# A change to a kernel

A Trainium2 kernel in Tile. Each change is traced through the code before it is run; then its result is given, and at the end why.

## The inputs

From the reference program:

~~~python
D_MODEL = 1024
BATCH = 1
SEQ = 512
DEPTH = 2
GRID_W = 64
CTX_LEN = 256
HEAD_DIM = 64
ROPE_BASE = 10000.0
EPS = 1e-6
NEG_INF = -1e30
Q_BLOCK = 128
NA_HEADS = 8
NA_WIN_R = 8
NA_WIN_C = 16
NA_QCB = 16
NA_KCB = 32
NA_WIDTH = NA_HEADS * HEAD_DIM
NA_SCALE = HEAD_DIM ** -0.5
MLA_HEADS = 8
MLA_Q_LORA = 384
MLA_KV_LORA = 256
MLA_NOPE = 64
MLA_ROPE = 32
MLA_V = 64
MLA_QK = MLA_NOPE + MLA_ROPE
MLA_WIDTH = MLA_HEADS * MLA_V
MLA_SCALE = MLA_QK ** -0.5
DIFF_HEADS = 4
DIFF_D = 64
DIFF_V = 2 * DIFF_D
DIFF_QK_WIDTH = DIFF_HEADS * 2 * DIFF_D
DIFF_WIDTH = DIFF_HEADS * DIFF_V
DIFF_SCALE = DIFF_D ** -0.5
N_BRANCH = 3
BRANCH_WIDTH = 512
IN_SPLITS = (NA_WIDTH, NA_WIDTH, NA_WIDTH,
             MLA_Q_LORA, MLA_KV_LORA, MLA_ROPE,
             DIFF_QK_WIDTH, DIFF_QK_WIDTH, DIFF_WIDTH,
             N_BRANCH * BRANCH_WIDTH, N_BRANCH * D_MODEL)
D_IN = sum(IN_SPLITS)
kernel_name = "hybrid_natten_mla_diffattn_prefix_dit"
~~~

The reference program's inputs, by name, type and shape:

~~~text
x: float32 [1, 512, 1024]
c: float32 [1, 1024]
ctx: float32 [1, 256, 1024]
c_ctx: float32 [1024]
norm_g: float32 [2, 1024]
w_ada: float32 [2, 1024, 3072]
b_ada: float32 [2, 3072]
w_in: float32 [2, 1024, 8352]
na_rpb: float32 [2, 8, 15, 31]
na_q_g: float32 [2, 64]
na_k_g: float32 [2, 64]
mla_cq_g: float32 [2, 384]
mla_ckv_g: float32 [2, 256]
w_uq: float32 [2, 384, 768]
w_ukv: float32 [2, 256, 1024]
mla_q_g: float32 [2, 96]
mla_k_g: float32 [2, 96]
diff_q_g: float32 [2, 64]
diff_k_g: float32 [2, 64]
diff_lq1: float32 [2, 64]
diff_lk1: float32 [2, 64]
diff_lq2: float32 [2, 64]
diff_lk2: float32 [2, 64]
diff_subln_g: float32 [2, 128]
w_br: float32 [2, 3, 512, 1024]
w_out: float32 [2, 1024, 1024]
~~~

## The kernel

This version passes the check below. Parts that the changes do not touch are left out, as marked.

~~~python
import math
from contextlib import ExitStack
import concourse.bass as bass
import concourse.tile as tile
from concourse import mybir
F32 = mybir.dt.float32
F32R = mybir.dt.float32r
AF = mybir.ActivationFunctionType
ALU = mybir.AluOpType
AX = mybir.AxisListType
P = 128
D = 1024
KT = 8
SEQ = 512
CTX = 256
NTOK = CTX + SEQ
NT = NTOK // P
DEPTH = 2
EPS = 1e-6
NA_SCALE = 64 ** -0.5
MLA_SCALE = 96 ** -0.5
DIFF_SCALE = 64 ** -0.5
NEG = -1e30
# ... lines 24 to 30 stand in the diff
C_N = 258
S_COSD, S_SIND, S_COSM, S_SINM = 0, 256, 512, 640
# ... lines 33 to 40 stand in the diff
    def __init__(self, ctx, tc, io):
        self.tc, self.nc, self.io = tc, tc.nc, io
        nc = self.nc
        self.cpool = ctx.enter_context(tc.tile_pool(name="cpool", bufs=1))
        self.lpool = ctx.enter_context(tc.tile_pool(name="lpool", bufs=2))
        self.wpool = ctx.enter_context(tc.tile_pool(name="wpool", bufs=1))
        self.ps = ctx.enter_context(tc.tile_pool(name="ps", bufs=1, space=bass.MemoryType.PSUM))
        self.dram = ctx.enter_context(tc.tile_pool(name="dram", bufs=1, space=bass.MemoryType.DRAM))
        self.nsplit = 0
        self.rowsd = {}
        self.uid = 0
        c = self.cst = self.cpool.tile([P, C_N], F32, name="cst")
        nc.sync.dma_start(c, io["cst"])
        self.ident = c[:, C_ID:C_ID + P]
        self.ones = c[:, C_ONE:C_ONE + P]
        self.nhalf = self.cpool.tile([P, 16], F32, name="nhalf")
        nc.gpsimd.memset(self.nhalf, -0.5)
        self.x1 = self.dram.tile([SEQ, D], F32, name="x1")
    def n(self, s):
        self.uid += 1
        return f"{s}_{self.uid}"
    def sc(self):
# ... lines 63 to 69 stand in the diff
        return self.ps.tile([P, 512], F32, tag="pj", bufs=self.NPJ, name=self.n("pj"))
    def mm3(self, out, a, b, first, last):
        mm = self.nc.tensor.matmul
        mm(out, a[0], b[0], start=first, stop=False)
        mm(out, a[0], b[1], start=False, stop=False)
        mm(out, a[1], b[0], start=False, stop=last)
    def split(self, hi, lo, src, he="a", le=None):
        nc = self.nc
        if he == "a":
            nc.scalar.copy(hi, src)
        elif he == "v":
            nc.vector.tensor_copy(hi, src)
        else:
            nc.gpsimd.tensor_scalar(hi, src, 1.0, 0.0, ALU.mult, ALU.add)
        (nc.gpsimd if le == "g" else nc.vector).tensor_tensor(lo, src, f(hi), ALU.subtract)
    def gsplit(self, hi, lo, src, g):
        self.nc.scalar.activation(hi, src, AF.Copy, scale=g)
        self.nc.vector.scalar_tensor_tensor(lo, src, g, f(hi), ALU.mult, ALU.subtract)
    def unit(self, src, shape, gain=None, pool=None):
# ... lines 89 to 95 stand in the diff
            for i in range(a):
                sl = slice(i * b, (i + 1) * b)
                nc.scalar.activation(w[:, 0, sl], st[:, sl], AF.Copy, scale=gain[:, i:i + 1])
                nc.vector.scalar_tensor_tensor(w[:, 1, sl], st[:, sl], gain[:, i:i + 1], f(w[:, 0, sl]), ALU.mult, ALU.subtract)
        else:
            self.nsplit += 1
            self.split(w[:, 0, :m], w[:, 1, :m], st[:, :m], "a", "g" if self.nsplit % 3 == 0 else "v")
        return [w[:, j, :m].rearrange("p (a b) -> p a b", a=a) for j in range(2)]
    def units(self, src, kstep, gain=None):
        _, k, nn = src.shape
        out = []
        for k0 in range(0, k, kstep):
            u = self.unit(src[:, k0:k0 + kstep, :], (kstep, nn), None if gain is None else gain[:, k0:k0 + kstep])
            out += [(u[0][:, i, :], u[1][:, i, :]) for i in range(kstep)]
        return out
    def rstd(self, out, ss, inv, cols):
        nc = self.nc
        nc.vector.tensor_scalar(out, ss, inv, EPS, ALU.mult, ALU.add)
        nc.gpsimd.tensor_tensor(out, out, self.nhalf[:, :cols], ALU.pow)
    def setup(self):
        nc, io = self.nc, self.io
        cc = self.cpool.tile([P, KT, 2], F32, name="cc")
        nc.sync.dma_start(cc, io["cc"])
# ... lines 119 to 128 stand in the diff
        pp = self.cpool.tile([P, PP_N], F32, name=f"pp{l}")
        nc.sync.dma_start(pp, io["pp"][l])
        g = self.cpool.tile([P, 4], F32, name=f"gg{l}")
        nc.vector.scalar_tensor_tensor(g[:, 0:1], pp[:, PP_NAQ:PP_NAQ + 1], NA_SCALE, pp[:, PP_NAK:PP_NAK + 1], ALU.mult, ALU.mult)
        nc.vector.memset(g[:, 1:2], 1.0)
# ... lines 134 to 140 stand in the diff
        r = self.lpool.tile([P, R_N], F32, tag="rows", bufs=1, name=f"rows{l}")
        nc.sync.dma_start(r, io["rp"][l])
        nc.vector.tensor_scalar(r[:, R_MK:R_MK + 32], r[:, R_MK:R_MK + 32], MLA_SCALE, None, ALU.mult)
        nc.vector.tensor_scalar(r[:, R_DK:R_DK + 64], r[:, R_DK:R_DK + 64], DIFF_SCALE, None, ALU.mult)
        lv = r[:, R_L:R_L + 256].rearrange("p (a b c) -> p a b c", a=2, b=2)
        pr = pool.tile([P, 2, 64], F32, tag="lamp", bufs=1, name=f"lamp{l}")
        nc.vector.tensor_tensor(pr, lv[:, :, 0, :], lv[:, :, 1, :], ALU.mult)
        e = self.lpool.tile([P, 2], F32, tag="lame", bufs=1, name=f"lame{l}")
        nc.vector.tensor_reduce(e, pr, AX.X, ALU.add)
        nc.scalar.activation(e, e, AF.Exp)
        nl = self.cpool.tile([P, 1], F32, name=f"nlam{l}")
        nc.vector.scalar_tensor_tensor(nl, e[:, 1:2], -Lp["lam_init"], e[:, 0:1], ALU.add, ALU.subtract)
        Lp["nlam"] = nl
        Lp["rows"] = r
    def ada_rows(self, l, ch, rows, pool, fast):
        nc, io = self.nc, self.io
        ps = self.bk() if fast else self.fl()
        w = io["w_ada"][l, ch]
# ... lines 159 to 214 stand in the diff
        nc, io = self.nc, self.io
        HL = DEPTH * 8
        E = self.dram.tile([HL, 8, 63, 8], F32, name="rpbE")
        self.biasd = self.dram.tile([HL, 3, P, 256], F32, name="rpbB")
# ... lines 219 to 231 left out
    def norm_tile(self, pool, xt):
        nc = self.nc
        junk = pool.tile([P, D], F32, tag="junk", bufs=1, name=self.n("junk"))
        ss = self.lpool.tile([P, 1], F32, tag="ssx", bufs=6, name=self.n("ssx"))
        nc.scalar.activation(junk, xt, AF.Square, accum_out=ss)
        self.rstd(ss, ss, 1.0 / D, 1)
        nc.vector.tensor_scalar(xt, xt, ss, None, ALU.mult)
    def hT_alloc(self, l):
        self.hctx = self.tc.tile_pool(name=f"hpool{l}", bufs=1, side="right")
        hpool = self.hctx.__enter__()
        self.h = [hpool.tile([P, KT, NTOK], F32R, tag=f"h{j}", name=f"h{l}_{j}") for j in range(2)]
    def make_h(self, l, pool, xn, s, ks=range(KT)):
        nc = self.nc
        A, B = self.L[l]["A"], self.L[l]["B"]
# ... lines 246 to 248 left out
        for k in ks:
            ps = self.bk() if k % 2 else self.pj()
            for t in range(ntl):
                nc.tensor.transpose(ps[:, t * P:(t + 1) * P], xn[t][:, k * P:(k + 1) * P], self.ident)
            tmp = pool.tile([P, 512], F32, tag="htmp", bufs=3, name=self.n("htmp"))[:, :w]
            hi, lo = (self.h[j][:, k, c0:c0 + w] for j in range(2))
            a, b = A[:, k, s:s + 1], B[:, k, s:s + 1]
            if k % 2:
                nc.vector.tensor_scalar(tmp, ps[:, :w], a, b, ALU.mult, ALU.add)
                self.split(hi, lo, tmp, "a", "g")
            else:
                nc.scalar.activation(tmp, ps[:, :w], AF.Identity, scale=a, bias=b)
                nc.gpsimd.tensor_scalar(hi, tmp, 1.0, 0.0, ALU.mult, ALU.add)
                nc.vector.tensor_tensor(lo, tmp, f(hi), ALU.subtract)
    def proj_tok(self, ps, ws, t):
        for k in range(KT):
            a = [self.h[j][:, k, t * P:(t + 1) * P] for j in range(2)]
            self.mm3(ps, a, ws[k], k == 0, k == KT - 1)
# ... lines 267 to 273 stand in the diff
                self.mm3(ps[:, :w], ws[k], [self.h[j][:, k, c0:c0 + w] for j in range(2)], k == 0, k == KT - 1)
            nc.scalar.activation(zs[:, c0:c0 + w], ps[:, :w], AF.Tanh, scale=0.5)
            nc.vector.scalar_tensor_tensor(zs[:, c0:c0 + w], zs[:, c0:c0 + w], 1.0, ps[:, :w], ALU.add, ALU.mult)
        return zs
    def cols(self, l):
        return ((0, 384), (384, 384)) if l == 0 else ((256, 512),)
    def proj_nd(self, l, kind, pr, pool, br):
        nc, io, Lp = self.nc, self.io, self.L[l]
        ws = self.units(io["w_qkv"][l, (0 if kind == "N" else 4) + pr], 2)
        qk = [pool.tile([P, 2, NTOK], F32R, tag="qk", name=self.n("qk")) for _ in range(2)]
        V = [pool.tile([P, 3, 256], F32R, tag="V", name=self.n("V")) for _ in range(2)]
        for tp in range(3):
            qks = []
            for t in (2 * tp, 2 * tp + 1):
                kv = l == 1 and t < 2
                o = P if kv else 0
# ... lines 290 to 306 stand in the diff
                    if t < 2:
                        nc.vector.tensor_tensor(q3, q3, br["G"][:, 2 - na:2].unsqueeze(2).to_broadcast([P, na, 2, 64]), ALU.mult)
                    else:
                        C, S = br["C"][:, t - 2], br["S"][:, t - 2]
                        t2 = pool.tile([P, 2, 2, 64], F32, tag="t2", name=self.n("t2"))
                        for x, y in ((0, 32), (32, 0)):
                            nc.gpsimd.tensor_tensor(t2[:, :, :, x:x + 32], q3[:, :, :, y:y + 32], S[:, :, x:x + 32].unsqueeze(2).to_broadcast([P, 2, 2, 32]), ALU.mult)
                        nc.vector.tensor_tensor(q3, q3, C.unsqueeze(2).to_broadcast([P, 2, 2, 64]), ALU.mult)
                        nc.vector.tensor_tensor(q3, q3, t2, ALU.add)
                qks.append(qn)
            kv = l == 1 and tp == 0
            pt = self.pj()
            for i, qn in enumerate(qks):
                for j in ((1,) if kv else (0, 1)):
                    nc.tensor.transpose(pt[:, j * 256 + i * P:j * 256 + (i + 1) * P], qn[:, j * P:(j + 1) * P], self.ident)
            c = slice(tp * 256, tp * 256 + 256)
            p3 = pt.rearrange("p (a t) -> p a t", a=2)
            if kind == "N":
                if not kv:
                    self.split(qk[0][:, 0, c], qk[1][:, 0, c], p3[:, 0])
                self.gsplit(qk[0][:, 1, c], qk[1][:, 1, c], p3[:, 1], Lp["g"][:, 0:1])
            else:
                o = 1 if kv else 0
                self.split(qk[0][:, o:, c], qk[1][:, o:, c], p3[:, o:])
        out = dict(V=V)
        out["q"] = lambda m, j, c0, w: qk[j][64 * m:64 * m + 64, 0, c0:c0 + w]
        out["k"] = lambda m, j, c0, w: qk[j][64 * m:64 * m + 64, 1, c0:c0 + w]
        if kind == "N":
            Vs = br["pool"].tile([P, 3, 256], F32R, tag="Vs", name=self.n("Vs"))
            nc.sync.dma_start(f(Vs[0:64, 0, :]), f(V[0][64:128, 2, :]))
            nc.sync.dma_start(f(Vs[0:64, 1:3, :]), f(V[1][64:128, 0:2, :]))
            nc.sync.dma_start(f(Vs[64:128, :, :]), f(V[1][0:64, :, :]))
            out["Vs"] = Vs
            out["bias"] = []
            for ty in range(3):
# ... lines 342 to 345 left out
                nc.gpsimd.tensor_tensor(bt[:, 0:2], bt[:, 0:2], bt[:, 2:3].to_broadcast([P, 2, 256]), ALU.add)
                out["bias"].append(bt)
        return out
    def vwrite(self, kind, vt, src):
        nc = self.nc
        if kind == "D":
            hi, lo, s = vt[:, 0:128], vt[:, 128:256], src
        else:
            v = vt.rearrange("p (a b) -> p a b", b=64)
            hi, lo = v[:, ::3, :], v[:, 1:3, :]
            s = src if len(src.shape) == 3 else src.rearrange("p (a b) -> p a b", b=64)
        nc.scalar.copy(hi, s)
        nc.vector.tensor_tensor(lo, s, f(hi), ALU.subtract)
    def mla_prep(self, l, pool, base):
# ... lines 360 to 366 stand in the diff
            C = pool.tile([P, 4, 32], F32, tag="mC" + nm, name=self.n("mC"))
            S = pool.tile([P, 4, 32], F32, tag="mS" + nm, name=self.n("mS"))
            g = r[:, o:o + 32]
            nc.gpsimd.tensor_tensor(C, cos, g.unsqueeze(1).to_broadcast([P, 4, 32]), ALU.mult)
            for a, b in ((0, 16), (16, 0)):
                nc.gpsimd.tensor_tensor(S[:, :, a:a + 16], sin[:, :, a:a + 16], g[:, b:b + 16].unsqueeze(1).to_broadcast([P, 4, 16]), ALU.mult)
            br["C" + nm], br["S" + nm] = C, S
        cq = self.dram.tile([NT, P, 2, 3, P], F32, name=f"cqd{l}")
        ck = self.dram.tile([NT, P, 2, 2, P], F32, name=f"ckd{l}")
        kr = pool.tile([P, NT, 32], F32, tag="kr", name=self.n("kr"))
        ssr = pool.tile([P, NT], F32, tag="ssr", name=self.n("ssr"))
        br.update(cq=cq, ck=ck, kr=kr, ssr=ssr)
        ws = self.units(io["w_ckv"][l], 2)
# ... lines 380 to 386 stand in the diff
            self.rstd(ss, ss, 1.0 / 256, 1)
            krt = kr[:, t, :]
            if t < 2:
                nc.vector.tensor_tensor(krt, ps[:, 256:288], r[:, R_MK:R_MK + 32], ALU.mult)
            else:
                t2 = pool.tile([P, 32], F32, tag="krt", name=self.n("krt"))
                C, S = br["Ck"][:, t - 2], br["Sk"][:, t - 2]
                nc.vector.tensor_tensor(krt, ps[:, 256:288], C, ALU.mult)
                nc.vector.tensor_tensor(t2[:, 0:16], ps[:, 272:288], S[:, 0:16], ALU.mult)
                nc.vector.tensor_tensor(t2[:, 16:32], ps[:, 256:272], S[:, 16:32], ALU.mult)
                nc.vector.tensor_tensor(krt, krt, t2, ALU.add)
            nc.vector.tensor_scalar(cn[:, 0:256], ps[:, 0:256], ss, None, ALU.mult)
            self.ctrans(pool, cn, ck, 2, t)
        ws = self.units(io["w_cq"][l], 2)
        for t in range(NT if l == 0 else 4):
# ... lines 402 to 408 stand in the diff
            nc.vector.tensor_scalar(cn[:, 0:384], ps[:, 0:384], ss, None, ALU.mult)
            self.ctrans(pool, cn, cq, 3, t)
        return br
    def ctrans(self, pool, cn, dst, nk, t):
        nc = self.nc
        pt = self.bk()
        for k in range(nk):
            nc.tensor.transpose(pt[:, k * P:(k + 1) * P], cn[:, k * P:(k + 1) * P], self.ident)
        v = pt[:, :nk * P].rearrange("p (k t) -> p k t", k=nk)
        ct = pool.tile([P, 2, nk, P], F32R, tag=f"c{nk}", name=self.n("ct"))
        nc.scalar.copy(ct[:, 0], v)
        nc.vector.tensor_tensor(ct[:, 1], v, f(ct[:, 0]), ALU.subtract)
        nc.sync.dma_start(dst[t], f(ct))
# ... lines 422 to 425 left out
    def proj_m(self, l, pr, pool, br):
        nc, io, Lp = self.nc, self.io, self.L[l]
        pp = Lp["pp"]
        wq = self.units(io["w_uq"][l, pr], 3, gain=pp[:, PP_CQ:PP_CQ + 3])
        wk = self.units(io["w_ukv"][l, pr], 2, gain=pp[:, PP_CKV:PP_CKV + 2])
        q, k = ([pool.tile([P, 2, NTOK], F32R, tag="qk", name=self.n("qk")) for _ in range(2)] for _ in range(2))
        V = [pool.tile([P, 3, 256], F32R, tag="V", name=self.n("V")) for _ in range(2)]
        g = Lp["g"][0:96, 1:2]
        for t in range(NT):
# ... lines 435 to 439 left out
                for i in range(3):
                    self.mm3(ps[:, 0:192], [cq[:, j, i, :] for j in range(2)], wq[i], i == 0, i == 2)
            ck = self.cload(br["pool"], br["ck"], 2, t)
# ... lines 443 to 469 stand in the diff
                else:
                    C, S = br["Cq"][:, t - 2].unsqueeze(1), br["Sq"][:, t - 2].unsqueeze(1)
                    t2 = pool.tile([P, 2, 2, 64], F32, tag="t2", name=self.n("t2"))[:, 0]
                    nc.gpsimd.tensor_tensor(t2[:, :, 0:16], x[:, :, 16:32], S[:, :, 0:16].to_broadcast([P, 2, 16]), ALU.mult)
                    nc.gpsimd.tensor_tensor(t2[:, :, 16:32], x[:, :, 0:16], S[:, :, 16:32].to_broadcast([P, 2, 16]), ALU.mult)
                    nc.gpsimd.tensor_tensor(x, x, C.to_broadcast([P, 2, 32]), ALU.mult)
                    nc.gpsimd.tensor_tensor(x, x, t2[:, :, 0:32], ALU.add)
            pt = self.pj()
            for j in range(4):
                if kv and j < 2:
                    continue
                nc.tensor.transpose(pt[0:96, j * P:(j + 1) * P], (qq if j < 2 else kn)[:, j % 2, 0:96], self.ident)
            p3 = pt[0:96].rearrange("p (a t) -> p a t", a=4)
            if not kv:
                self.split(q[0][0:96, :, tc_], q[1][0:96, :, tc_], p3[:, 0:2])
            self.gsplit(k[0][0:96, :, tc_], k[1][0:96, :, tc_], p3[:, 2:4], g)
        out = dict(V=V)
# ... lines 487 to 489 left out
    def attn(self, l, kind, pr, a, zs, pool, ud):
        for grp in (range(3) if l == 0 else (1, 2)):
            self.attn_group(l, kind, a, zs, pool, ud, grp)
    def vtile(self, a, tt, m):
        v = a["V"][tt // 3][:, tt % 3, :]
        return v[:, m * P:(m + 1) * P]
    def attn_group(self, l, kind, a, zs, pool, ud, grp):
        nc, Lp = self.nc, self.L[l]
# ... lines 498 to 503 left out
        def newpt():
            return [[pool.tile([P, 2, 256], F32R, tag="pt", name=self.n("pt")) for _ in range(2)] for _ in range(nkt // 2)]
        def trans(src, pts, j):
            for b0 in range(0, nkt, 4):
                n = min(4, nkt - b0)
                pt = self.bk()
                for i in range(n):
                    nc.tensor.transpose(pt[:, i * P:(i + 1) * P], src[:, (b0 + i) * P:(b0 + i + 1) * P], self.ident)
                for i in range(0, n, 2):
                    v = pt[:, i * P:(i + 2) * P].rearrange("p (k t) -> p k t", k=2)
                    h, lo = (pts[(b0 + i) // 2][x][:, :, j * P:(j + 1) * P] for x in range(2))
                    nc.scalar.copy(h, v)
# ... lines 516 to 521 left out
            p = pool.tile([P, 768], F32, tag="P", name=self.n("P"))[:, :nk]
# ... lines 523 to 533 left out
                nc.vector.tensor_tensor(s[:, :, 256:512], s[:, :, 256:512], a["bias"][QTYPE[qt - 2]][:, 0:2], ALU.add)
# ... lines 535 to 541 left out
            return pool.tile([P, 8], F32, tag="st", name=self.n("st"))
        full = [(0, 0, 256)] if isctx else [(0, 0, 512), (512, 512, 256)]
        if kind != "D":
            u = pool.tile([P, 256], F32, tag="ut", name=self.n("u"))
            if kind == "N" or isctx:
                pts = [newpt() for _ in range(2)]
                for j in range(2):
                    s = pair_scores(j)
                    st = newst()
# ... lines 551 to 555 left out
            else:
                for m in range(2):
                    pts = newpt()
                    for j in range(2):
                        s = self.sc()
                        scores(m, s, (2 * grp + j) * P, full)
                        st = newst()
# ... lines 563 to 566 left out
        else:
            pts = newpt()
            r0 = pool.tile([P, 2], F32, tag="r0", name=self.n("r0"))
            for j in range(2):
                st = newst()
# ... lines 572 to 595 left out
            u = pool.tile([P, 256], F32, tag="ut", name=self.n("u"))
            sq = pool.tile([P, 256], F32, tag="ut", name=self.n("dsq"))
            nc.scalar.activation(sq, o[:, 0:256], AF.Square)
            nc.vector.scalar_tensor_tensor(u, o[:, 0:256], Lp["g"][:, 2:3], zs[:, c0:c0 + 256], ALU.mult, ALU.mult)
            pn = self.bk()
            for j in range(2):
                mm(pn[:, j:j + 1], sq[:, j * P:(j + 1) * P], self.ones[:, 0:1], start=True, stop=True)
            st = newst()
            nc.vector.tensor_tensor(st[:, 0:2], r0, r0, ALU.mult)
            nc.vector.tensor_tensor(st[:, 0:2], st[:, 0:2], pn[:, 0:2], ALU.mult)
            nc.vector.tensor_scalar(st[:, 0:2], st[:, 0:2], 1.0 / P, EPS, ALU.mult, ALU.add)
            nc.gpsimd.tensor_tensor(st[:, 2:4], st[:, 0:2], self.nhalf[:, 0:2], ALU.pow)
            nc.vector.tensor_tensor(st[:, 2:4], st[:, 2:4], r0, ALU.mult)
            dg = pool.tile([P, 256], F32, tag="ut", name=self.n("dg"))
            for j in range(2):
                nc.vector.tensor_scalar(dg[:, j * P:(j + 1) * P], self.ident, st[:, 2 + j:3 + j], None, ALU.mult)
            pb = self.bk()
# ... lines 613 to 616 left out
        self.split(uh[:, 0, :], uh[:, 1, :], u, "g", "v")
        nc.sync.dma_start(ud[:, :, c0:c0 + 256], f(uh))
    def av2(self, kind, a, pts, pool, u, grp, m, nkt):
        nc = self.nc
        o = self.bk()
        ops = []
        for kt in range(nkt):
            ph = [pts[kt // 2][i][:, kt % 2, :] for i in range(2)]
            if kt < 2 or kind == "M":
# ... lines 626 to 637 left out
        tmp = pool.tile([P, 256], F32, tag="ut", name=self.n("ot"))
        mine, other = slice(64 * m, 64 * m + 64), slice(64 - 64 * m, 128 - 64 * m)
        nc.scalar.copy(tmp[mine, :], o[other, 0:256])
        nc.vector.tensor_tensor(u[mine, :], o[mine, 0:256], tmp[mine, :], ALU.add)
    def phase1(self, l):
        nc, tc, Lp = self.nc, self.tc, self.L[l]
        ud = self.dram.tile([3, 4, P, 2, NTOK], F32, name=f"ud{l}")
# ... lines 645 to 651 stand in the diff
            pool = _Pool(base, bufs)
            gms = list(range(24))
            if l == 0:
                ada = [(0, 4), (0, 5), (1, 2), (1, 0), (1, 3), (1, 1)]
            else:
                ada = [(1, 4), (1, 5)]
# ... lines 658 to 664 stand in the diff
                    kind, pr, a, zs = prev
                    self.attn(l, kind, pr, a, zs, pool, ud[BI[kind], pr])
                if it:
                    kind, pr = it[0], int(it[1])
                    if kind == "M":
# ... lines 670 to 673 left out
                if l == 0 and step == 0:
                    self.bias_gather(pool.tile([P, 512], F32, tag="th", name="zero")[:, 0:P])
                if prev:
                    for g in range(NGM[step - 1]):
# ... lines 678 to 683 left out
    def gm(self, l, i, pool):
        nc = self.nc
        ws = self.units(self.io["w_gm"][l, i], 4)
        for c0, w in self.cols(l):
            c = slice(c0, c0 + w)
            ps = self.fl()
            for k in range(KT):
                self.mm3(ps[:, :w], ws[k], [self.h[j][:, k, c] for j in range(2)], k == 0, k == KT - 1)
            th = pool.tile([P, 512], F32, tag="th", name=self.n("th"))[:, :w]
            nc.scalar.activation(th, ps[:, :w], AF.Tanh, scale=0.5)
            nc.sync.dma_start(self.th[i][:, c], th)
    def diff_tables(self, l, pool):
        nc = self.nc
        r = self.L[l]["rows"]
        G = r[:, R_DQ:R_DQ + 128].rearrange("p (a b) -> p a b", a=2)
        C = pool.tile([P, 4, 2, 64], F32, tag="dC", name=f"dC{l}")
# ... lines 700 to 706 stand in the diff
        for t in range(4):
            nc.gpsimd.tensor_tensor(C[:, t], G, cos[:, t].unsqueeze(1).to_broadcast([P, 2, 64]), ALU.mult)
            for a, b in ((0, 32), (32, 0)):
                nc.gpsimd.tensor_tensor(S[:, t, :, a:a + 32], G[:, :, b:b + 32], sin[:, t, a:a + 32].unsqueeze(1).to_broadcast([P, 2, 32]), ALU.mult)
        return dict(G=G, C=C, S=S)
    def phase2(self, l, ud):
        nc, tc, io = self.nc, self.tc, self.io
        t0 = 0 if l == 0 else 2
        with ExitStack() as es:
            pool = es.enter_context(tc.tile_pool(name=f"p2_{l}", bufs=1))
            y = [pool.tile([P, KT, NTOK], F32R, name=f"y{l}_{j}") for j in range(2)]
            with tc.tile_pool(name=f"p2u_{l}", bufs=1, side="right") as pu, tc.tile_pool(name=f"p2a_{l}", bufs=1) as pa:
                us = []
                for b in range(3):
                    for pr in range(4):
                        u = [(pu if b < 2 else pa).tile([P, NTOK], F32R, tag=f"uT{b}_{pr}_{j}", bufs=1, name=self.n("uT")) for j in range(2)]
# ... lines 723 to 725 left out
                for n in range(KT):
                    ths = []
                    wbs = []
                    for b in range(3):
                        th = pa.tile([P, NTOK], F32, tag="tht", bufs=3, name=self.n("tht"))
                        nc.sync.dma_start(th[:, t0 * P:], self.th[b * KT + n][:, t0 * P:])
                        ths.append(th)
                        wbs.append(self.units(io["w_br"][l, b, n], 4))
                    for c0, w in self.cols(l):
                        c = slice(c0, c0 + w)
                        yf = pa.tile([P, 512], F32, tag="yf", bufs=2, name=self.n("yf"))[:, :w]
                        for b in range(3):
                            pb = (self.bk, self.pj, self.fl)[b]()
                            for k in range(4):
                                self.mm3(pb[:, :w], wbs[b][k], [us[4 * b + k][j][:, c] for j in range(2)], k == 0, k == 3)
                            th = ths[b][:, c]
                            if b == 0:
                                nc.vector.scalar_tensor_tensor(yf, th, 1.0, pb[:, :w], ALU.add, ALU.mult)
                            else:
                                nc.vector.scalar_tensor_tensor(th, th, 1.0, pb[:, :w], ALU.add, ALU.mult)
                                nc.gpsimd.tensor_tensor(yf, yf, th, ALU.add)
                        self.split(y[0][:, n, c], y[1][:, n, c], yf, "a", "v")
# ... lines 748 to 755 stand in the diff
                for t in order:
                    x = pb_.tile([P, D], F32, tag=f"x{t}", name=f"xn{l}_{t}")
                    src = io["ctx"][t * P:(t + 1) * P] if t < 2 else (io["x"] if l == 0 else self.x1)[(t - 2) * P:(t - 1) * P]
                    nc.sync.dma_start(x, src)
                    xs[t] = x
                for ch in range(4):
                    ws = self.units(io["w_out"][l, ch], 2)
                    c = slice(ch * 256, ch * 256 + 256)
                    for t in order:
                        ps = (self.bk, self.pj, self.fl)[t % 3]()
                        for k in range(KT):
                            self.mm3(ps[:, 0:256], [y[j][:, k, t * P:(t + 1) * P] for j in range(2)], ws[k], k == 0, k == KT - 1)
                        tmp = pb_.tile([P, 256], F32, tag="xt", bufs=3, name=self.n("xt"))
                        nc.vector.tensor_tensor(tmp, ps[:, 0:256], gate[1 if t < 2 else 0][:, c], ALU.mult)
                        nc.gpsimd.tensor_tensor(xs[t][:, c], xs[t][:, c], tmp, ALU.add)
                for t in order:
# ... lines 772 to 781 left out
    def run(self):
        nc, tc, io = self.nc, self.tc, self.io
        with tc.tile_pool(name="start", bufs=1) as sp:
# ... lines 785 to 787 left out
            for t in range(NT):
                x = sp.tile([P, D], F32, tag=f"x{t}", name=f"x0_{t}")
                nc.sync.dma_start(x, io["ctx"][t * P:(t + 1) * P] if t < 2 else io["x"][(t - 2) * P:(t - 1) * P])
                xs.append(x)
# ... lines 792 to 804 stand in the diff
        for l in range(DEPTH):
            ud = self.phase1(l)
            self.hctx.__exit__(None, None, None)
            self.phase2(l, ud)
class _Pool:
    def __init__(self, pool, bufs):
        self.pool, self.bufs = pool, bufs
    def tile(self, shape, dt, tag, name, bufs=None):
        return self.pool.tile(shape, dt, tag=tag, name=name, bufs=self.bufs[tag] if bufs is None else bufs)
def _consts(np):
# ... lines 815 to 825 stand in the diff
    for co, so, dim in ((S_COSD, S_SIND, 64), (S_COSM, S_SINM, 32)):
        nf = dim // 4
        inv = np.float32(10000.0) ** (-np.arange(nf, dtype=np.float32) / np.float32(nf))
        ang = np.concatenate([row[:, None] * inv, col[:, None] * inv], -1).astype(np.float32)
        co_, si_ = np.cos(ang), np.sin(ang)
        for off, a, b in ((co, co_, co_), (so, -si_, si_)):
            full = np.concatenate([a, b], -1).reshape(4, P, dim).transpose(1, 0, 2)
            rope[:, off:off + 4 * dim] = full.reshape(P, 4 * dim)
    mask = np.zeros((P, 3, 256), np.float32)
    for ty, b in enumerate((0, 1, 3)):
        qc = b * 16 + np.arange(P) // 8
        kc = BAND[b] // 8 + np.arange(256) // 8
        cs = np.clip(qc - 8, 0, 48)
        inside = (kc[None] >= cs[:, None]) & (kc[None] < cs[:, None] + 16)
        mask[:, ty] = np.where(inside, 0.0, NEG)
    return c, selb, rope, mask
def _layout(np, i):
    a = {k: np.asarray(v) for k, v in i.items()}
    o = {}
    o["cst"], o["selb"], o["rope"], o["mask"] = _consts(np)
# ... lines 846 to 852 stand in the diff
    na = w[..., 0:1536].reshape(DEPTH, P, KT, 3, 4, P)
    df = w[..., 2208:3744].reshape(DEPTH, P, KT, 3, 4, P)
    o["w_qkv"] = np.concatenate([z.transpose(0, 4, 1, 2, 3, 5).reshape(DEPTH, 4, P, KT, 384) for z in (na, df)], 1)
    o["w_cq"] = w[..., 1536:1920]
    o["w_ckv"] = w[..., 1920:2208]
    o["w_z"] = w[..., 3744:5280].reshape(DEPTH, P, KT, 12, P).transpose(0, 3, 1, 2, 4)
    o["w_gm"] = w[..., 5280:8352].reshape(DEPTH, P, KT, 24, P).transpose(0, 3, 1, 2, 4)
    o["w_br"] = a["w_br"].reshape(DEPTH, 3, 4, P, KT, P).transpose(0, 1, 4, 3, 2, 5)
    o["w_out"] = kp(a["w_out"]).reshape(DEPTH, P, KT, 4, 256).transpose(0, 3, 1, 2, 4)
    o["w_uq"] = kp(a["w_uq"]).reshape(DEPTH, P, 3, 4, 192).transpose(0, 3, 1, 2, 4)
    o["w_ukv"] = kp(a["w_ukv"]).reshape(DEPTH, P, 2, 4, 256).transpose(0, 3, 1, 2, 4)
    o["rpb"] = a["na_rpb"].reshape(DEPTH * 8, 15, 31).transpose(0, 2, 1)
    pad = lambda g: np.concatenate([g, np.zeros((DEPTH, P - g.shape[-1]), np.float32)], -1)[..., None]
# ... lines 866 to 872 stand in the diff
    return {k: np.ascontiguousarray(v) for k, v in o.items()}
def kernel(**inputs):
    import numpy as _np
# ... lines 876 to 879 left out
    arrays, io = {}, {}
    for name, a in lay.items():
        arrays[f"in_{name}"] = a
        io[name] = nc.dram_tensor(f"in_{name}", a.shape, mybir.dt.from_np(a.dtype), kind="ExternalInput").ap()
    io["out"] = nc.dram_tensor("out_0", (SEQ, D), F32, kind="ExternalOutput").ap()
# ... lines 885 to 889 left out
    return _np.ascontiguousarray(out.reshape(64, 8, D).transpose(1, 0, 2).reshape(1, SEQ, D))
~~~

## The check

Each version is built for the chip and then run in the instruction-level simulator with its race detector on. The run must end, and the outputs must be finite and agree with the reference within bounds. A version can fail by a data race, a semaphore race, a deadlock, NaN or inf, wrong values, a read of memory that it has not written, or a refusal by the build. The simulator fills memory that was never written with NaN and refuses most reads of bytes that still belong to an earlier tile. Tile gives a tile its slot at its first write; tiles of one tag take their slots in the order in which the code first writes them, while other ready work may be reordered; a deadlock over slots is found when the kernel is built. The race detector takes semaphore waits and drains, with what follows from them, as order. Queue order serves between TensorE's matmuls and transposes, except in the row-tile case below; on another engine it does not order a compute instruction's write after an earlier compute instruction's read, whatever the distance. It also counts as data races, when nothing orders them, two engines on one PSUM bank and 32-partition quadrant, reads included; two matmuls from different row tiles of one tiling mode into one bank and quadrant; and two Pool instructions in which different Q7 cores both read or both write the same 16 partitions, the cores being counted from each operand's start partition. A wait on an engine's compute instruction covers its earlier compute instructions. Most reads of SBUF or PSUM bytes last written under another tensor's name are refused, padding included.

## Change 1, to the kernel above

~~~diff
--- before.py
+++ after.py
@@ -24,7 +24,7 @@
 BAND = (0, 64, 192, 256)
 QTYPE = (0, 1, 1, 2)
 OFFS = (0, -8, -16)
-NGM = (2, 1, 2, 1, 2, 2, 2, 2, 2, 2, 3, 3)
+NGM = (0, 1, 5) * 4
 C_ID = 0
 C_ONE = 128
 C_SEL = 256
@@ -33,8 +33,8 @@
 S_N = 768
 R_MQ, R_MK, R_DQ, R_DK, R_L = 0, 32, 64, 128, 192
 R_N = 448
-PP_NG, PP_NAQ, PP_NAK, PP_CKV, PP_CQ, PP_MQ, PP_MK, PP_SUB = 0, 8, 9, 10, 12, 15, 16, 17
-PP_N = 18
+PP_NG, PP_NAQ, PP_NAK, PP_CKV, PP_CQ, PP_MQ, PP_MK, PP_SUB, PP_BA = 0, 8, 9, 10, 12, 15, 16, 17, 18
+PP_N = 34
 def f(ap):
     return ap.bitcast(F32)
 class Mixer:
@@ -63,7 +63,7 @@
         return self.ps.tile([P, 1024], F32, tag="sc", bufs=self.NSC, name=self.n("sc"))
     def bk(self):
         return self.ps.tile([P, 512], F32, tag="bk", bufs=self.NBK, name=self.n("bk"))
-    NSC, NBK, NPJ, NFL = 1, 2, 3, 1
+    NSC, NBK, NPJ, NFL = 1, 2, 2, 2
     def fl(self):
         return self.ps.tile([P, 512], F32, tag="fl", bufs=self.NFL, name=self.n("fl"))
     def pj(self):
@@ -89,7 +89,7 @@
         nc = self.nc
         a, b = shape
         m = a * b
-        st = self.wpool.tile([P, 768], F32, tag="ws", bufs=2, name=self.n("ws"))
+        st = self.wpool.tile([P, 768], F32, tag="ws", bufs=3, name=self.n("ws"))
         nc.sync.dma_start(st[:, :m], src.rearrange("p a b -> p (a b)"))
         w = self.wpool.tile([P, 2, 768], F32R, tag="w", bufs=5, name=self.n("w"))
         if gain is not None:
@@ -119,10 +119,9 @@
         th = self.cpool.tile([P, KT, 2], F32, name="cth")
         nc.scalar.activation(th, cc, AF.Tanh, scale=0.5)
         nc.vector.scalar_tensor_tensor(th, th, 1.0, cc, ALU.add, ALU.mult)
-        nc.vector.tensor_scalar(th, th, 0.5, None, ALU.mult)
-        self.sT = self.cpool.tile([P, KT, 4], F32R, name="sT")
-        nc.scalar.copy(self.sT[:, :, 0:2], th)
-        nc.vector.tensor_tensor(self.sT[:, :, 2:4], th, f(self.sT[:, :, 0:2]), ALU.subtract)
+        self.sT = self.cpool.tile([P, KT, 32], F32, name="sT")
+        nc.gpsimd.memset(self.sT, 0.0)
+        nc.vector.tensor_scalar(self.sT[:, :, 0:2], th, 0.5, None, ALU.mult)
         self.L = [self.layer_params(l) for l in range(DEPTH)]
     def layer_params(self, l):
         nc, io = self.nc, self.io
@@ -134,7 +133,8 @@
         nc.vector.scalar_tensor_tensor(g[0:64, 1:2], pp[0:64, PP_MQ:PP_MQ + 1], MLA_SCALE, pp[0:64, PP_MK:PP_MK + 1], ALU.mult, ALU.mult)
         lam_init = 0.8 - 0.6 * math.exp(-0.3 * l)
         nc.vector.tensor_scalar(g[:, 2:3], pp[:, PP_SUB:PP_SUB + 1], 1.0 - lam_init, None, ALU.mult)
-        return dict(pp=pp, g=g, lam_init=lam_init)
+        A, B = (self.cpool.tile([P, KT, 2], F32, name=f"{nm}{l}") for nm in "AB")
+        return dict(pp=pp, g=g, lam_init=lam_init, A=A, B=B)
     def layer_rows(self, l, pool):
         nc, io = self.nc, self.io
         Lp = self.L[l]
@@ -159,56 +159,48 @@
         for k in range(KT):
             if fast:
                 st = pool.tile([P, 512], F32, tag="fs", bufs=16, name=self.n("fs"))
-                nc.sync.dma_start(st, w[:, k])
-                wt = pool.tile([P, 2, 512], F32R, tag="fw", bufs=4, name=self.n("fw"))
-                self.split(wt[:, 0], wt[:, 1], st, "a", "v")
-                u = (wt[:, 0], wt[:, 1])
             else:
-                u = [x[:, 0, :] for x in self.unit(w[:, k:k + 1, :], (1, 512))]
-            for j in range(2):
-                nc.tensor.matmul(ps[0:4, :], self.sT[:, k, :], u[j], start=(k == 0 and j == 0), stop=(k == KT - 1 and j == 1))
-        nc.vector.tensor_copy(rows[0:4, :], ps[0:4, :])
+                st = self.wpool.tile([P, 768], F32, tag="ws", bufs=3, name=self.n("ws"))[:, :512]
+            nc.sync.dma_start(st, w[:, k])
+            g = 32 * (k % 4)
+            nc.tensor.matmul(ps[g:g + 32, :], self.sT[:, k, :], st, start=k < 4, stop=k >= 4, tile_position=(0, g))
+        nc.vector.tensor_copy(rows, ps)
     def ada_later(self, l, ch, pool):
-        if l not in self.rowsd:
-            self.rowsd[l] = self.dram.tile([6, 4, 512], F32, name=f"rowsd{l}")
         rows = pool.tile([P, 512], F32, tag="th", name=self.n("arow"))
         self.ada_rows(l, ch, rows, pool, False)
-        self.nc.sync.dma_start(self.rowsd[l][ch], rows[0:4, :])
-    def ada_load(self, l, ch, pool):
-        rows = pool.tile([5, 512], F32, tag="arow", bufs=2, name=self.n("arow"))
-        self.nc.sync.dma_start(rows[0:4, :], self.rowsd[l][ch])
-        self.nc.sync.dma_start(rows[4:5, :], self.io["b_ada"][l:l + 1, ch * 512:(ch + 1) * 512])
-        return rows
-    def ada_ss(self, l, hf, get):
+        if ch < 4:
+            self.ada_ss(l, ch, rows, self.fl())
+            return
+        if l not in self.rowsd:
+            self.rowsd[l] = self.dram.tile([2, 4, 2, 512], F32, name=f"rowsd{l}")
+        for g in range(4):
+            self.nc.sync.dma_start(self.rowsd[l][ch - 4, g], rows[32 * g:32 * g + 2, :])
+    def ada_ss(self, l, ch, rows, pt):
         nc = self.nc
         Lp = self.L[l]
-        if hf == 0:
-            Lp["A"] = self.lpool.tile([P, KT, 2], F32, tag="A", name=f"A{l}")
-            Lp["B"] = self.lpool.tile([P, KT, 2], F32, tag="B", name=f"B{l}")
-        sel = self.cst[0:5, C_SEL:C_SEL + 2]
-        for part, dst in ((1, Lp["A"]), (0, Lp["B"])):
-            rows = get(part * 2 + hf)
-            pt = self.bk()
-            for i in range(4):
-                nc.tensor.matmul(pt[:, 2 * i:2 * i + 2], rows[0:5, i * P:(i + 1) * P], sel, start=True, stop=True)
-            v = pt[:, 0:8].rearrange("p (k s) -> p k s", s=2)
-            d = dst[:, 4 * hf:4 * hf + 4, :]
-            if part == 1:
-                g = Lp["pp"][:, PP_NG + 4 * hf:PP_NG + 4 * hf + 4].unsqueeze(2).to_broadcast([P, 4, 2])
-                nc.vector.scalar_tensor_tensor(d, v, 1.0, g, ALU.add, ALU.mult)
-            else:
-                nc.vector.tensor_copy(d, v)
+        part, hf = ch // 2, ch % 2
+        sel = self.cst[:, C_SEL:C_SEL + 2]
+        for i in range(4):
+            nc.tensor.matmul(pt[:, 2 * i:2 * i + 2], rows[:, i * P:(i + 1) * P], sel, start=True, stop=True)
+        v = pt[:, 0:8].rearrange("p (k s) -> p k s", s=2)
+        col = lambda o: Lp["pp"][:, o + 4 * hf:o + 4 * hf + 4].unsqueeze(2).to_broadcast([P, 4, 2])
+        d = Lp["AB"[1 - part]][:, 4 * hf:4 * hf + 4, :]
+        nc.vector.tensor_tensor(d, v, col(PP_BA + 8 * part), ALU.add)
+        if part == 1:
+            nc.vector.scalar_tensor_tensor(d, d, 1.0, col(PP_NG), ALU.add, ALU.mult)
     def ada_gate(self, l, pool):
         nc = self.nc
         strs = (0, 1) if l == 0 else (0,)
         gate = [pool.tile([P, D], F32, tag=f"gate{s}", bufs=1, name=f"gate{l}_{s}") for s in strs]
-        selb = pool.tile([5, 2, P], F32, tag="selb", bufs=1, name=f"selb{l}")
+        selb = pool.tile([9, 2, P], F32, tag="selb", bufs=1, name=f"selb{l}")
         nc.sync.dma_start(selb, self.io["selb"])
         for hf in range(2):
-            rows = self.ada_load(l, 4 + hf, pool)
+            rows = pool.tile([9, 512], F32, tag="arow", bufs=2, name=self.n("arow"))
+            nc.sync.dma_start(rows[0:8, :], self.rowsd[l][hf].rearrange("g s n -> (g s) n"))
+            nc.sync.dma_start(rows[8:9, :], self.io["b_gate"][l:l + 1, hf * 512:(hf + 1) * 512])
             for s in strs:
                 ps = self.bk()
-                nc.tensor.matmul(ps, selb[:, s, :], rows[0:5, :], start=True, stop=True)
+                nc.tensor.matmul(ps, selb[:, s, :], rows[0:9, :], start=True, stop=True)
                 nc.scalar.mul(gate[s][:, hf * 512:(hf + 1) * 512], ps, 0.25)
         return gate
     def bias_gather(self, z):
@@ -267,7 +259,7 @@
     def zgate(self, l, zi, sub, pool):
         nc, io = self.nc, self.io
         ws = self.units(io["w_z"][l, zi], 4)
-        zs = pool.tile([P, NTOK], F32, tag="zs", bufs=2, name=self.n("zs"))
+        zs = pool.tile([P, NTOK], F32, tag="zs", name=self.n("zs"))
         for c0, w in self.cols(l):
             ps = self.fl()
             for k in range(KT):
@@ -290,17 +282,15 @@
                 ng = 2 if kv else 4
                 ps = self.pj()
                 self.proj_tok(ps[:, o:384], [(a[:, o:], b[:, o:]) for a, b in ws], t)
-                qn = pool.tile([P, 448], F32, tag="qn", name=self.n("qn"))
-                nc.scalar.copy(qn[:, o:256], ps[:, o:256])
+                qn = pool.tile([P, 384], F32, tag="qn", name=self.n("qn"))
                 self.vwrite(kind, V[t // 3][:, t % 3, :], ps[:, 256:384])
-                sq = pool.tile([P, 320], F32, tag="sq", name=self.n("sq"))
-                nc.scalar.activation(sq[:, o:256], qn[:, o:256], AF.Square)
+                nc.scalar.activation(qn[:, o:256], ps[:, o:256], AF.Square)
                 ss = pool.tile([P, 4], F32, tag="ss", name=self.n("ss"))
-                nc.vector.tensor_reduce(ss[:, :ng], sq[:, o:256].rearrange("p (a b) -> p a b", b=64), AX.X, ALU.add)
+                nc.vector.tensor_reduce(ss[:, :ng], qn[:, o:256].rearrange("p (a b) -> p a b", b=64), AX.X, ALU.add)
                 self.rstd(ss[:, :ng], ss[:, :ng], 1.0 / 64, ng)
                 r = ss[:, :ng].unsqueeze(2).to_broadcast([P, ng, 64])
                 v4 = lambda x: x[:, o:256].rearrange("p (a b) -> p a b", b=64)
-                nc.vector.tensor_tensor(v4(qn), v4(qn), r, ALU.mult)
+                nc.vector.tensor_tensor(v4(qn), v4(ps), r, ALU.mult)
                 if kind == "D":
                     q3 = qn[:, o:256].rearrange("p (a m b) -> p a m b", m=2, b=64)
                     na = ng // 2
@@ -360,7 +350,7 @@
         nc, io, Lp = self.nc, self.io, self.L[l]
         r = Lp["rows"]
         br = dict(pool=pool)
-        rt = base.tile([P, 448], F32, tag="qn", name=self.n("rt"))
+        rt = base.tile([P, 384], F32, tag="qn", name=self.n("rt"))
         nc.sync.dma_start(rt[:, 0:256], io["rope"][:, S_COSM:S_COSM + 256])
         cos, sin = (rt[:, o:o + 128].rearrange("p (t a) -> p t a", t=4) for o in (0, 128))
         for nm, o in (("q", R_MQ), ("k", R_MK)):
@@ -380,7 +370,7 @@
         for t in range(NT):
             ps = self.pj()
             self.proj_tok(ps[:, 0:288], ws, t)
-            junk = cn = base.tile([P, 448], F32, tag="qn", name=self.n("cn"))
+            junk = cn = base.tile([P, 384], F32, tag="qn", name=self.n("cn"))
             ss = pool.tile([P, 1], F32, tag="mss", name=self.n("mss"))
             nc.scalar.activation(junk[:, 0:256], ps[:, 0:256], AF.Square, accum_out=ss)
             nc.scalar.activation(junk[:, 256:288], ps[:, 256:288], AF.Square, accum_out=ssr[:, t:t + 1])
@@ -402,7 +392,7 @@
             t += 0 if l == 0 else 2
             ps = self.pj()
             self.proj_tok(ps[:, 0:384], ws, t)
-            junk = cn = base.tile([P, 448], F32, tag="qn", name=self.n("cn"))
+            junk = cn = base.tile([P, 384], F32, tag="qn", name=self.n("cn"))
             ss = pool.tile([P, 1], F32, tag="mss", name=self.n("mss"))
             nc.scalar.activation(junk[:, 0:384], ps[:, 0:384], AF.Square, accum_out=ss)
             self.rstd(ss, ss, 1.0 / 384, 1)
@@ -443,27 +433,26 @@
             for i in range(2):
                 self.mm3(ps[:, 192:448], [ck[:, j, i, :] for j in range(2)], wk[i], i == 0, i == 1)
             o = 192 if kv else 0
-            qn = pool.tile([P, 448], F32, tag="qn", name=self.n("qn"))
-            nc.scalar.copy(qn[:, o:448], ps[:, o:448])
-            self.vwrite("M", V[t // 3][:, t % 3, :], qn[:, 192:448].rearrange("p (h s d) -> p h s d", h=2, s=2)[:, :, 1, :])
-            kn = qn[:, 192:448].rearrange("p (h d) -> p h d", h=2)
+            qn = pool.tile([P, 384], F32, tag="qn", name=self.n("qn"))
+            kv4 = ps[:, 192:448].rearrange("p (h s d) -> p h s d", h=2, s=2)
+            self.vwrite("M", V[t // 3][:, t % 3, :], kv4[:, :, 1, :])
+            kn = qn[:, 192:384].rearrange("p (h d) -> p h d", h=2)
             qq = qn[:, 0:192].rearrange("p (h d) -> p h d", h=2)
-            sq = pool.tile([P, 320], F32, tag="sq", name=self.n("sq"))
             ss = pool.tile([P, 4], F32, tag="ss", name=self.n("ss"))
-            sk = sq[:, 192:320].rearrange("p (h d) -> p h d", h=2)
-            nc.scalar.activation(sk, kn[:, :, 0:64], AF.Square)
+            sk = kn[:, :, 0:64]
+            nc.scalar.activation(sk, kv4[:, :, 0, :], AF.Square)
             nc.vector.tensor_reduce(ss[:, 2:4], sk, AX.X, ALU.add)
             nc.vector.tensor_scalar(ss[:, 2:4], ss[:, 2:4], br["ssr"][:, t:t + 1], None, ALU.add)
             if not kv:
-                nc.scalar.activation(sq[:, 0:192], qn[:, 0:192], AF.Square)
-                nc.vector.tensor_reduce(ss[:, 0:2], sq[:, 0:192].rearrange("p (h d) -> p h d", h=2), AX.X, ALU.add)
+                nc.scalar.activation(qn[:, 0:192], ps[:, 0:192], AF.Square)
+                nc.vector.tensor_reduce(ss[:, 0:2], qq, AX.X, ALU.add)
             o = 2 if kv else 0
             self.rstd(ss[:, o:4], ss[:, o:4], 1.0 / 96, 4 - o)
             rk = ss[:, 2:4].unsqueeze(2)
-            nc.vector.tensor_tensor(kn[:, :, 0:64], kn[:, :, 0:64], rk.to_broadcast([P, 2, 64]), ALU.mult)
+            nc.vector.tensor_tensor(kn[:, :, 0:64], kv4[:, :, 0, :], rk.to_broadcast([P, 2, 64]), ALU.mult)
             nc.gpsimd.tensor_tensor(kn[:, :, 64:96], br["kr"][:, t, :].unsqueeze(1).to_broadcast([P, 2, 32]), rk.to_broadcast([P, 2, 32]), ALU.mult)
             if not kv:
-                nc.vector.tensor_tensor(qq, qq, ss[:, 0:2].unsqueeze(2).to_broadcast([P, 2, 96]), ALU.mult)
+                nc.vector.tensor_tensor(qq, ps[:, 0:192].rearrange("p (h d) -> p h d", h=2), ss[:, 0:2].unsqueeze(2).to_broadcast([P, 2, 96]), ALU.mult)
                 x = qq[:, :, 64:96]
                 if t < 2:
                     nc.gpsimd.tensor_tensor(x, x, Lp["rows"][:, R_MQ:R_MQ + 32].unsqueeze(1).to_broadcast([P, 2, 32]), ALU.mult)
@@ -645,7 +634,7 @@
         BI = {"N": 0, "M": 1, "D": 2}
         self.th = self.dram.tile([24, P, NTOK], F32, name=f"thd{l}")
         self.th = self.dram.tile([24, P, NTOK], F32, name=f"thd{l}")
-        bufs = dict(qk=6, V=4, P=3, pt=8, zs=2, u=1, ut=4, sq=2, ss=4, qn=4, st=4, t2=2, r0=2, th=1,
+        bufs = dict(qk=6, V=4, P=3, pt=8, zs=2, u=1, ut=4, ss=4, qn=4, st=4, t2=1, r0=2, th=1,
                     dC=1, dS=1, c2=1, c3=1, mss=4, krt=2, Vs=1, bias=2,
                     mCq=1, mSq=1, mCk=1, mSk=1, kr=1, ssr=1)
         with tc.tile_pool(name=f"p1_{l}", bufs=1) as base:
@@ -658,7 +647,7 @@
             step = 0
             br = {"D": self.diff_tables(l, pool), "N": dict(pool=pool), "M": self.mla_prep(l, pool, pool)}
             prev = None
-            order = ["M0", "N0", "M1", "N1", "M2", "N2", "M3", "N3", "D0", "D1", "D2", "D3"]
+            order = ["M0", "N0", "D0", "M1", "N1", "D1", "M2", "N2", "D2", "M3", "N3", "D3"]
             for it in order + [None]:
                 cur = None
                 if prev:
@@ -700,7 +689,7 @@
         S = pool.tile([P, 4, 2, 64], F32, tag="dS", name=f"dS{l}")
         cs = []
         for o in (S_COSD, S_SIND):
-            rt = pool.tile([P, 448], F32, tag="qn", name=self.n("rt"))
+            rt = pool.tile([P, 384], F32, tag="qn", name=self.n("rt"))
             nc.sync.dma_start(rt[:, 0:256], self.io["rope"][:, o:o + 256])
             cs.append(rt[:, 0:256].rearrange("p (t a) -> p t a", t=4))
         cos, sin = cs
@@ -748,8 +737,6 @@
             gate = self.ada_gate(l, pool)
             if l == 0:
                 self.layer_rows(1, pool)
-                for hf in range(2):
-                    self.ada_ss(1, hf, lambda ch: self.ada_load(1, ch, pool))
             with tc.tile_pool(name=f"p2b_{l}", bufs=1) as pb_:
                 order = (0, 1, 2, 3, 4, 5)[t0:]
                 xs = {}
@@ -792,13 +779,11 @@
             for t in range(NT):
                 self.norm_tile(sp, xs[t])
             self.layer_rows(0, sp)
-            def get(ch):
-                rows = sp.tile([5, 512], F32, tag="arow", bufs=2, name=self.n("arow"))
-                nc.sync.dma_start(rows[4:5, :], io["b_ada"][0:1, ch * 512:(ch + 1) * 512])
-                self.ada_rows(0, ch, rows, sp, True)
-                return rows
             for hf in range(2):
-                self.ada_ss(0, hf, get)
+                for ch in (2 + hf, hf):
+                    rows = sp.tile([P, 512], F32, tag="arow", bufs=2, name=self.n("arow"))
+                    self.ada_rows(0, ch, rows, sp, True)
+                    self.ada_ss(0, ch, rows, self.bk())
                 ks = range(4 * hf, 4 * hf + 4)
                 self.make_h(0, sp, xs[0:2], 1, ks)
                 self.make_h(0, sp, xs[2:6], 0, ks)
@@ -815,11 +800,11 @@
     c = np.zeros((P, C_N), np.float32)
     c[:, C_ID:C_ID + P] = np.eye(P)
     c[:, C_ONE:C_ONE + P] = 1.0
-    selb = np.zeros((5, 2, P), np.float32)
+    selb = np.zeros((9, 2, P), np.float32)
+    selb[8] = 1.0
     for s in range(2):
-        rows = np.array([s == 0, s == 1, s == 0, s == 1, 1], np.float32)
-        c[0:5, C_SEL + s] = rows
-        selb[:, s] = rows[:, None]
+        c[s::32, C_SEL + s] = 1.0
+        selb[s:8:2, s] = 1.0
     rope = np.zeros((P, S_N), np.float32)
     t = np.arange(SEQ)
     row, col = (t % 8).astype(np.float32), (t // 8).astype(np.float32)
@@ -846,7 +831,7 @@
     o["x"] = a["x"][0].reshape(8, 64, D).transpose(1, 0, 2).reshape(SEQ, D)
     o["ctx"] = a["ctx"][0]
     o["cc"] = np.stack([a["c"][0], a["c_ctx"]], -1).reshape(KT, P, 2).transpose(1, 0, 2)
-    o["b_ada"] = a["b_ada"]
+    o["b_gate"] = a["b_ada"][:, 2 * D:]
     kp = lambda w: w.reshape(DEPTH, -1, P, w.shape[-1]).transpose(0, 2, 1, 3)
     o["w_ada"] = kp(a["w_ada"]).reshape(DEPTH, P, KT, 6, 512).transpose(0, 3, 1, 2, 4)
     w = kp(a["w_in"])
@@ -866,7 +851,7 @@
     two = lambda g: np.concatenate([g, g], -1)[..., None]
     col = lambda g: g.reshape(DEPTH, -1, P).transpose(0, 2, 1)
     o["pp"] = np.concatenate([col(a["norm_g"]), two(a["na_q_g"]), two(a["na_k_g"]), col(a["mla_ckv_g"]), col(a["mla_cq_g"]),
-                              pad(a["mla_q_g"]), pad(a["mla_k_g"]), col(a["diff_subln_g"])], -1)
+                              pad(a["mla_q_g"]), pad(a["mla_k_g"]), col(a["diff_subln_g"]), col(a["b_ada"][:, :2 * D])], -1)
     rp = np.concatenate([a["mla_q_g"][:, 64:], a["mla_k_g"][:, 64:], a["diff_q_g"], a["diff_k_g"],
                          a["diff_lq1"], a["diff_lk1"], a["diff_lq2"], a["diff_lk2"]], -1)
     o["rp"] = np.broadcast_to(rp[:, None, :], (DEPTH, P, R_N))
~~~

### Trace

Step 1. Hunks in order.
- NGM: new counts of gate units per step.
- PP_BA and PP_N: 16 more columns in `pp`.
- NPJ 3 to 2, NFL 1 to 2: PSUM banks.
- `unit`: "ws" bufs 2 to 3.
- `setup`: `sT` becomes F32 [P, 8, 32], padded with zeros.
- `layer_params`: A and B move to `cpool`.
- `ada_rows`, `ada_later`, `ada_ss`, `ada_gate`: column-tiled fp32 matmuls, selector over 128 partitions, `rowsd` reshaped, `selb` with 9 rows.
- `zgate`: the "zs" count comes from the dict.
- `proj_nd`, `mla_prep`, `proj_m`, `diff_tables`: "qn" 448 to 384 wide, "sq" removed, PSUM read in place of a copy.
- `phase1`: dict and unit order.
- `phase2`, `run`: `ada_ss` calls moved.
- `_consts`, `_layout`: selectors, `b_gate`, bias columns in `pp`.

Step 2. NGM. `(0, 1, 5) * 4` has 12 entries and sums to 24. The old tuple sums to 24 too, matching `gms = list(range(24))`. Entry `NGM[step - 1]` is read for steps 1 to 12. The lines that pop `gms` and `ada` (678 to 683) are left out. A pop of `ada` tied to the gate units would still have 24 chances for 6 entries; the exact condition cannot be seen.

Step 3. PSUM space. "sc" is 4096 bytes, 2 banks; bk 2, pj 2, fl 2. The total is 8 banks of 2 KiB, exactly the size the Trainium skill's PSUM page gives.

Can two pj slots deadlock? In `proj_nd`, `ps` for t=0 takes slot 0, t=1 slot 1, and `pt` needs slot 0. The last reader of the first `ps` is `tensor_tensor(v4(qn), v4(ps), r)`, which needs only `ss` and `qn`, never `pt`. Slot 0 frees, and the chain moves on. In the middle trip (tp=1) the order is the same with the slots swapped. `proj_m` has one long-lived `ps` and one `pt`, whose inputs come after the last read of `ps`. No cycle.

Step 4. `ada_rows`, by hand. k=0: g=0, output `ps[0:32]`, start true. k=1: g=32; k=2: 64; k=3: g=96, start true. k=4: g=0, start false, accumulates on quadrant 0; k=7: g=96, stop true.

Does a start at k=1 wipe quadrant 0's bits in the same bank? The PSUM page of the Trainium skill makes the zero region the bank times the quadrants written, and M=32 at g writes one quadrant. So k=4 finds its bits set and adds. Every quadrant gets exactly two k's, covering all 8.

All four tiles have row position 0 and K=128, so no pair comes from different row tiles. The column position equals the output's start partition, as the tile position must. Operands: `sT[:, k, :]` is 128 x 32 fp32, `st` 128 x 512 fp32, output 512 fp32 in one bank. Both are now F32, so the dtypes agree.

`tensor_copy(rows, ps)` reads 128 partitions; the four outputs of 32 rows write all of them. Rows 2 to 31 of each quadrant are zero, because `memset(self.sT, 0.0)` precedes the write of columns 0:2, tracked on one tile. No unwritten PSUM is read.

Step 5. Staging. The slow path takes "ws" tiles [P, 768], sliced to 512, with 3 slots, same shape and count as in `unit`. Each is written by DMA, read by one matmul, and free. The fast path has 16 "fs" slots for 8 tiles per call. `rows` in `ada_later` uses "th", bufs=1: written by the copy, read by `ada_ss` or four DMAs, then free. `ada_rows` holds one fl tile and `ada_ss` gets a second; even the copy already frees the first.

Step 6. `ada_ss`. `sel = cst[:, 256:258]`, inside C_N = 258. `c[s::32, C_SEL + s] = 1.0` sets rows s, 32+s, 64+s, 96+s, exactly the live rows. The product sums the four partials per stream. Four matmuls with start true into columns 0:2, 2:4, 4:6, 6:8 clear one another's bits but not their data, and none accumulates later.

Mapping: ch=2 gives part 1, hf 0, `"AB"[0]` = A, bias columns 18+8+0 = 26:30. ch=1 gives part 0, hf 1, B, columns 18+4 = 22:26. `col(b_ada[:, :2*D])` yields 16 columns, shift then scale, and ch=2 begins at column 1024, the scale. For part 1, (d + 1) times gain follows. The widths sum as 8+1+1+2+3+1+1+1+16 = 34 = PP_N. Each VectorE instruction has at most one PSUM input.

Step 7. Is A or B of layer 1 written before `make_h(1, ...)`? The removed phase2 call did this before; now `ada_later` handles (1,2), (1,0), (1,3), (1,1) in phase 1 of layer 0. `pp` exists since `layer_params`. Names A0, B0, A1, B1 are distinct, with `cpool` bufs=1, as `pp{l}` is used. All eight k columns of each are covered by hf 0 and 1. For layer 0, `run` does ch 2, 0 and then k 0..3, and ch 3, 1 before k 4..7.

Step 8. The gate. `rowsd` is [2, 4, 2, 512]; `rows[32g:32g+2]` goes to `[ch-4, g]`, for ch 4 and 5, so all of it is written. The reader forms 8 rows numbered 2g+s; row 8 is `b_gate`, columns hf*512 of `b_ada[:, 2*D:]`. `selb[s:8:2, s]` picks rows s, 2+s, 4+s, 6+s, and `selb[8] = 1.0` adds the bias. K=9 on both operands, all written. Layer 1's (1,4), (1,5) run in phase 1 of layer 1.

Step 9. `proj_nd`. ScalarE writes squares to `qn[:, o:256]`, VectorE reduces them, then overwrites `qn` with ps times r. Tile tracks these hazards. For kv, o=128, only j=1 is transposed, so 0:128 is unread.

Step 10. `proj_m`. `kn` is now 192:384 with stride 96. Squares fill 0:64 of each head, are reduced, then overwritten from `kv4[:, :, 0, :]`; GpSimd writes 64:96 from SBUF `kr`. The transposes read 0:96, all written. `kv4[:, :, 1, :]` is [P, 2, 64], and `vwrite` takes three-dimensional sources as they are. With kv, `ps[:, 0:192]` is never read. No GpSimd operand lies in PSUM: `x` is a view of `qn`.

ScalarE and VectorE now share the `ps` bank more; Tile serializes same-bank pairs of two engines. Other "qn" users need at most 384 columns (`cn[:, 0:384]`, three transposes).

Step 11. t2=1: each t2 is read by the add of its own t, then freed; nothing later holds it. The new order gives qk demand M 4 + N 2 = 6, N 2 + D 2 = 4, D 2 + M 4 = 6, within 6. V needs 2+2 of 4, zs 2 of 2. The dict entry "sq" has no printed user left; attention's `sq` uses tag "ut".

Step 12. Space in phase 1, per partition: saved qn 1024, sq 2560, t2 1024 = 4608. Added ws 3072, sT 896, pp 128 = 4096; A and B move between pools at equal size. The net falls by 512 bytes. Phase 2 grows by about 4 KiB: y 49152, us 73728, tht 9216, yf 4096, w 30720, ws 9216 give 176128, plus about 18 KiB for gate, arow, selb, lamp, `cpool` and `lpool`, about 190 KiB in all, below 208 KiB.

Step 13. Weighing. No fault was found on the printed lines. The riskiest new access is the accumulation of k=4..7 in four column tiles of one bank, closed by `start=k < 4` with quadrant-wise zero regions. What remains open is the unseen popping of `ada`. The forecast is a pass.

Verdict before the run: it passes the check (chance of passing: 82 in 100).

### Result

The version passed the check.

## Why change 1 passed

A near version deadlocked:

~~~text
DeadlockException: Deadlock detected!
Tile rows1_12356 (needed by I-12357, InstDMACopy from kernel.py::142) is waiting for a slot of tag 'rows' of pool 'lpool' (bufs=1); all of that tag's slots are held by rows0_156.
Tile pt_419_2261 (needed by I-2303, InstTensorTensor from kernel.py::507) is waiting for a slot of tag 'pt' of pool 'p1_0' (bufs=7); all of that tag's slots are held by pt_412_2254, pt_413_2255, pt_414_2256, pt_415_2257, pt_416_2258, pt_417_2259, pt_418_2260.
Tile bk_432_2346 (needed by I-2347, InstMatmult from kernel.py::628) is waiting for a slot of tag 'bk' of pool 'ps' (bufs=2); all of that tag's slots are held by bk_425_2295, bk_431_2337.
[cut]
~~~

From that version to this one (the hunks that bear on the fault; 7 others are left out):

~~~diff
--- before.py
+++ after.py
@@ -637,5 +635,5 @@
         self.th = self.dram.tile([24, P, NTOK], F32, name=f"thd{l}")
         self.th = self.dram.tile([24, P, NTOK], F32, name=f"thd{l}")
-        bufs = dict(qk=6, V=4, P=3, pt=7, zs=2, u=1, ut=4, sq=2, ss=4, qn=4, st=4, t2=2, r0=2, th=1,
+        bufs = dict(qk=6, V=4, P=3, pt=8, zs=2, u=1, ut=4, ss=4, qn=4, st=4, t2=1, r0=2, th=1,
                     dC=1, dS=1, c2=1, c3=1, mss=4, krt=2, Vs=1, bias=2,
                     mCq=1, mSq=1, mCk=1, mSk=1, kr=1, ssr=1)
~~~

Slot demand of the "pt" tag is where the near version broke. `pts = [newpt() for _ in range(2)]` makes two groups, each of `nkt // 2` pairs. The line setting `nkt` is left out; the bias add on `s[:, :, 256:512]` implies 512 keys for an "N" group, so likely `nkt` is 4. Then 2 × 2 × 2 = 8 tiles.

`trans(src, pts, j)` writes only columns `j * P:(j + 1) * P`, so all eight get their first write at j=0, are completed at j=1, and are read later by `av2`. None can free earlier. `pt=8` in the changed `bufs = dict(...)` line covers that.

The near version had `pt=7`. Its message names pt_419, first written by an InstTensorTensor, waiting while pt_412 to pt_418 hold all seven slots: eight consecutive names, the last likely the low half in `trans`. The "bk" entry likely follows: bk_425 is kept by the subtract that cannot issue. The "rows" entry fits too: `layer_rows(1, pool)` comes after the stuck phase. The message is cut, and no run of the near version with only `pt=8` changed is shown.

The rule, from the message and the code: a tag needs as many slots as tiles first written before any of them can be released.

On a chip. No chip run of this version is shown, and a pass in the simulator leaves that open.

The trace in hindsight. The forecast rests on step 4 (`start=k < 4`, one quadrant per `g`), steps 6 to 8 on selectors and layout, and step 11 on slots. Step 11 recounts correctly for qk (6, 4, 6 of 6), V, zs and t2, but never counts "pt", the tag on which the near version stopped. This change leaves `pt=8` as it was, so the omission cost nothing, yet a count that likely has no slot to spare stayed unexamined.

The byte sums of step 12 hold: 4608 saved, 4096 added. Step 2 rested on the left-out lines that pop `gms` and `ada`. The pass settles in the simulator that layer 1's A and B are written in time, and at the build that two pj slots and one t2 slot suffice.

To carry over. When a change edits a dict of slot counts, recount each tag's simultaneously live tiles, above all where a loop writes column slices of a whole set of tiles before any is read.
